# A change to a kernel

A Trainium2 kernel in raw Bass. Each change is traced through the code before it is run; then its result is given, and at the end why.

## The inputs

From the reference program:

~~~python
D_MODEL = 1024
BATCH = 1
SEQ = 512
DEPTH = 1
DEC_BATCH = 8
DEC_SEQ = 8
PAST_LEN = 2048
PAGE_SIZE = 128
CONV_DIM = 512
CONV_WIDTH = 31
N_HEADS = 8
QK_NOPE = 64
QK_ROPE = 32
QK_HEAD = QK_NOPE + QK_ROPE
V_HEAD = 64
Q_LORA = 384
KV_LORA = 256
ROPE_BASE = 10000.0
SCALE = QK_HEAD ** -0.5
Q_BLOCK = 128
D_FF = 2816
EPS = 1e-6
IN_SPLITS = (2 * CONV_DIM,
             2 * CONV_DIM + Q_LORA,
             2 * CONV_DIM + Q_LORA + KV_LORA,
             2 * CONV_DIM + Q_LORA + KV_LORA + QK_ROPE,
             2 * CONV_DIM + Q_LORA + KV_LORA + QK_ROPE + D_MODEL)
IN_COLS = 2 * CONV_DIM + Q_LORA + KV_LORA + QK_ROPE + 2 * D_MODEL
kernel_name = 'macaron_conv_mla_gated_hybrid_step'
~~~

The reference program's inputs, by name, type and shape:

~~~text
x_prompt: float32 [1, 512, 1024]
x_sample: float32 [8, 8, 1024]
cache_ckv: float32 [1, 160, 128, 256]
cache_kpe: float32 [1, 160, 128, 32]
state_conv: float32 [1, 8, 30, 512]
page_table: int32 [8, 16]
norm_ffn1: float32 [1, 1024]
ffn1_w_gu: float32 [1, 1024, 5632]
ffn1_w_down: float32 [1, 2816, 1024]
norm_mix: float32 [1, 1024]
w_in: float32 [1, 1024, 3744]
conv_w: float32 [1, 31, 512]
conv_b: float32 [1, 512]
conv_ln_g: float32 [1, 512]
conv_ln_b: float32 [1, 512]
w_conv_out: float32 [1, 512, 1024]
q_a_norm: float32 [1, 384]
w_uq: float32 [1, 384, 768]
kv_a_norm: float32 [1, 256]
w_uk: float32 [1, 256, 8, 64]
w_uv: float32 [1, 256, 8, 64]
q_head_norm: float32 [1, 96]
k_head_norm: float32 [1, 96]
w_attn_out: float32 [1, 512, 1024]
w_out: float32 [1, 1024, 1024]
norm_ffn2: float32 [1, 1024]
ffn2_w_gu: float32 [1, 1024, 5632]
ffn2_w_down: float32 [1, 2816, 1024]
~~~

## The kernel

This version passes the check below. Parts that the changes do not touch are left out, as marked.

~~~python
from contextlib import ExitStack
import numpy as np
import concourse.bass as bass
from concourse import mybir
F32 = mybir.dt.float32
F32R = mybir.dt.float32r
I32 = mybir.dt.int32
ALU = mybir.AluOpType
ACT = mybir.ActivationFunctionType
AX = mybir.AxisListType.X
ds = bass.ds
P = 128
D = 1024
KD = D // P
TP, NS, DS_ = 512, 8, 8
TS = NS * DS_
T = TP + TS
HALF = T // 2
# ... lines 19 to 22 left out
DFF = 2816
FT = DFF // P
DK = FT // 2
# ... lines 26 to 29 left out
H, DN, DR, DV = 8, 64, 32, 64
DH = DN + DR
QL, KL = 384, 256
# ... lines 33 to 42 left out
HQ = H * DS_
# ... lines 44 to 46 left out
KQ = KN + SQ
RAWS, HIS = 4, 2
PLAIN = (3, 3)
SEVEN = (FT - PLAIN[0], FT - PLAIN[1])
# ... lines 51 to 73 left out
def layer(nc, x_prompt, x_sample, cache_ckv, cache_kpe, state_conv, page_table, w, const, out):
    ctx = ExitStack()
    with ctx:
# ... lines 77 to 89 left out
        ring_at = here(RAWS * DK * P * 4)
        w_rawbuf = place("w_rawbuf", [P, RAWS, DK * P], F32, ring_at)
        w_lobuf = place("w_lobuf", [P, RAWS, DK * P], F32R, ring_at)
        hi_at = cursor[0]
        w_hibuf = keep("w_hibuf", [P, HIS, DK * P], F32R)
# ... lines 95 to 113 left out
        XB = 4 * KD * T
        B0 = A0 + 27264
        A_AT = B0 + 7 * 8 * KH * HALF
        x_hi = place("x_hi", [P, KD, T], F32R, A0)
        x_lo = place("x_lo", [P, KD, T], F32R, A0 + XB)
        a_hi = place("a_hi", [P, FT, T], F32R, A0 + 2 * XB)
        a = place("a", [P, FT, T], F32, A_AT)
        a_lo = place("a_lo", [P, FT, T], F32R, A_AT)
        assert A_AT + 4 * FT * T <= nc.sbuf_usable_end and A0 + 2 * XB + 4 * FT * T <= A_AT, room
# ... lines 123 to 128 left out
        assert kvg_at + 28672 <= B0 and ring_at + 28672 <= hi_at + 8 * DK * P
# ... lines 130 to 160 left out
        v_nat = place("v_nat", [P, PT_TILES, H * DV], F32, ring_at + 8 * DK * P)
        qaT = [place(f"qaT{k}", [P, T], F32, at) for k, at in enumerate((tb_at, sumsq_at, S2 + 22656))]
        cT = place("cT", [P, KL // P, T], F32, S2 + 15104)
        c_new = place("c_new", [TS, KL], F32, hi_at + 4 * DK * P + 4 * KD * P)
# ... lines 165 to 179 left out
        q_pe = place("q_pe", [P, NS, 4, HQ], F32, ring_at + 8 * DK * P)
        q_lat = place("q_lat", [P, KL // P, NS, H, DS_], F32, hi_at + 4 * DK * P)
# ... lines 182 to 185 left out
        kq_lo = [place(f"kq_lo{k}", [P, 2, SQ + KN + SQ], F32R, at) for k, at in enumerate((S2 + 35968, ring_at + 8 * DK * P + 8192))]
        o_all = [place(f"o_all{k}", [P, H, NS, DS_], F32, at) for k, at in enumerate((A0 + 33504, S2 + 38528))]
        assert S2 + 38528 + 4 * H * TS <= S3
        assert S2 + 35968 + 8 * (SQ + KN + SQ) <= S3 and 8192 + 8 * (SQ + KN + SQ) <= 2 * 4 * DK * P
# ... lines 190 to 201 left out
        fold = place("fold", [P, 2, HQ], F32, hi_at + 4 * DK * P + 4 * KD * P + 4 * KL)
# ... lines 203 to 213 left out
        assert 4 * (NP + 1) * 2 * HQ + 8 * PAGE_COLS <= 8 * DK * P and 2 * HI_SLOT + 4 * KL <= 4 * DK * P
        assert 4 * KD * P + 4 * KL + 8 * HQ <= 4 * DK * P and HI_SLOT + 4 * PAGE_COLS <= 3136 and tb_at + 4 * NS * NP + 3136 + 4 <= A0
# ... lines 216 to 230 left out
        assert A_AT + 4 * T * (max(PLAIN) + 1) <= X2
        ps = ctx.enter_context(nc.psum_tensor("ps", [P, 8, 512], F32))
# ... lines 233 to 247 left out
        w_hi_done, w_lo_done, w_used = sem("w_hi_done"), sem("w_lo_done"), sem("w_used")
# ... lines 249 to 251 left out
        x_done = sem("x_done")
# ... lines 253 to 280 left out
        ckv_in, kpe_in = ([[first[b], *both_in[b]] for b in range(2)] for first in (first_ckv_in, first_kpe_in))
# ... lines 282 to 299 left out
        PV_BANK = 5
        V_BANKS = (7, 3, 2, 5)
        def score_tile(i, k0=0):
            bank, at = ((2, 0), (2, P), (3, 0), (4, 0))[i]
            return ps[:, bank, at + k0 * P:at + (i + 1) * P]
        def stage(eng, h):
            for m, (dst, src) in enumerate(((q_head, q_nat), (k_head, k_nat))):
                inv = head_ss[:, m, 0:PT_TILES, ds(h, 1)].broadcast_to([P, PT_TILES, DH])
                ins = eng.tensor_tensor(dst[:, :, :], src[:, 0:PT_TILES, ds(h, 1), :].rearrange("p i h d -> p i (h d)"), inv, ALU.mult)
            ins.then_inc(staged, 1)
        GLU_TAPS, LAT_TAPS, GATE_TAPS, GATE2_TAPS = 4, 5, 5, 4
        AT_LAT = (CT - 1) * GLU_TAPS
        AT_GATE = AT_LAT + (LATC - 1) * LAT_TAPS
        AT_GATE2 = AT_GATE + KD * GATE_TAPS
        AT_LOOP = AT_GATE2 + 4 * GATE2_TAPS
        assert AT_LOOP == (CT - 1) * W
        block = ctx.enter_context(nc.Block())
        stores = [0]
        n_ffn1_up, n_ffn1_down = 0, 2 * PLAIN[0]
        n_glu = n_ffn1_down + 2 * KD
        n_lat = n_glu + 2 * CT
        n_gate = n_lat + LATC
        n_merge = n_gate + 2 * KD
        n_wout = n_merge + KD
        n_ffn2_up = n_wout + KD
        n_ffn2_down = n_ffn2_up + 2 * PLAIN[1]
        q_ffn1_up = 4
        q_glu = q_ffn1_up + 2 * PLAIN[0] + 2
        assert q_glu % 4 == 0 and PLAIN[0] % 2 and PLAIN[1] % 2
        q_state = q_glu + 4
        q_latent = q_glu + 2 * CT + 1
        q_urows = q_latent + LATC
        q_gate = q_urows + 1
        q_rows = q_gate + KD
        q_gate2 = q_rows + NT
        q_cols = q_gate2 + 4
        q_gate3 = q_cols + NT
        q_qkv = q_gate3 + 4
        q_o = q_qkv + 2 * NT
        q_merge = q_o + CT
        q_ffn2_up = q_merge + KD
        assert q_ffn2_up % 4 == 0
        U0 = (0, SEVEN[0])
        def glu_base(j):
            return q_glu if j < 2 else q_glu + 1
        def of(u, m, c):
            return m * u + c if isinstance(u, int) else u[0] * (2 * m) + (m * u[1] + c)
        def set_uses(f, u, b, more):
            return 32 * (f * ((SEVEN[0] + 1 - b) // 2) + more) + (16 * (u - b) if isinstance(u, int) else u[0] * 32 + 16 * (u[1] - b))\
                if isinstance(u, int) else u[0] * 32 + (16 * (u[1] - b) + 32 * (f * ((SEVEN[0] + 1 - b) // 2) + more))
        def unit_sums(f, u, m, c):
            return of(u, m, m * U0[f] + c)
        def dve_lows(f, u, c):
            return unit_sums(f, u, 3, c + 3 * (f + (0 if isinstance(u, int) and u == 0 else 1)))
        def pool_lows(f, u, c):
            return unit_sums(f, u, 3, c - 3 * (f + 1))
        def seven_bank(f, slot):
            return (4 + IN_ORDER.index(slot)) % 8
        def freed_after(t):
            return max(1, -(-(A0 + 2 * XB + 4 * T * (t + 1) - B0) // (8 * KH * HALF)) - 1)
        def wview(name):
            return w[name][0].rearrange("(k p) c -> p k c", p=P)
        def load_chunk(sp, n, r, src, k0, k1, col, width, wait=True):
            if wait:
                sp.wait_ge(w_used, n - (RAWS - 1))
            mid = (k0 + k1) // 2
            dst = w_rawbuf[:, r, 0:(k1 - k0) * width].rearrange("p (k c) -> p k c", c=width)
            for a, b in ((k0, mid), (mid, k1)):
                sp.dma_start(dst[:, a - k0:b - k0, :], src[:, a:b, ds(col, width)]).then_inc(w_in_sem[r], 16)
        def arrived(n, r):
            return 32 * (n // RAWS + 1) if isinstance(n, int) else (n - r) * (32 // RAWS) + 32
        def split_hi(act, n, r, size, free=True):
            act.wait_ge(w_in_sem[r], arrived(n, r))
            if free:
                act.wait_ge(w_used, n - (HIS - 1))
            act.activation(w_hibuf[:, r % HIS, 0:size], w_rawbuf[:, r, 0:size], ACT.Copy).then_inc(w_hi_done, 1)
        def split_lo(pool, n, r, size):
            pool.wait_ge(w_hi_done, n + 1)
            for c in range(4):
                part = slice(c * size // 4, (c + 1) * size // 4)
# ... lines 380 to 394 stand in the diff
                if wait_k:
                    wait_k(k)
                off = (w0 + i) * width
                wh = w_hibuf[:, r % HIS, off:off + width]
                wl = w_lobuf[:, r, off:off + width]
                for j, (a, b) in enumerate(((wh, hi), (wh, lo), (wl, hi))):
                    for h in range(2):
                        mm = pe.matmul(ps[0:width, 2 * s + h, 0:HALF], a, b[:, k, h * HALF:(h + 1) * HALF],
                                       start=first and i == 0 and j == 0,
                                       stop=last and i == len(kts) - 1 and j == 2)
            return mm
        KEY_TILE = LATC - 1
        assert LAT - KEY_TILE * P == DR
        def key_parts(n):
            return w_hibuf[:, n % HIS, 0:2 * KD * DR].rearrange("p (k j c) -> p k j c", j=2, c=DR)
        def key_raw(n):
            return w_rawbuf[:, n % RAWS, 0:KD * DR].rearrange("p (k c) -> p k c", c=DR)
        def sequences(eng, seq):
            seq(0, 0, 1, False, True)
            with eng.Fori(0, NS // 2 - 2) as i:
                seq(i * 2 + 1, 1, i + 1, True, True)
                seq(i * 2 + 2, 0, i + 2, True, True)
            seq(NS - 3, 1, NS // 2 - 1, True, True)
            seq(NS - 2, 0, NS // 2, True, True)
            seq(NS - 1, 1, NS // 2, True, False)
        STACKED = NS - 2
        SOFT = 6
        PAIRS, EARLY_PAIRS = NP // 2, len(c_hi)
        SPLITS = PAIRS + 2
        HIGHS = PAIRS + 2
        LATE_AT = 11
        def stacked(s):
            return not isinstance(s, int) or s <= STACKED
        def page_lo(b, t):
            return c_lo_first[:, t, :] if t < NP // 4 else c_lo[:, b, t, :]
        def pair_made(r, j):
            return r * SPLITS + (EARLY_PAIRS + 1 if j < EARLY_PAIRS else j + 3)
        def high_made(r, j):
            return r * HIGHS + (j + 1 if j < EARLY_PAIRS else j + 3)
        def exp_made(r, half):
            if stacked(r + 1):
                return r * HIGHS + (EARLY_PAIRS + 1 + half)
            return STACKED * HIGHS + (r - STACKED) * 2 + (1 + half)
        PEB = 6
        LN_MEAN, LN_VAR = (NS - 3, 8), (NS - 2, 10)
        THIRD = T // 3
        def at(s, t):
            return (s, t) if isinstance(s, int) else (None, t)
        def kpe_page(s, g):
            return 3 if at(s, g) == (0, 0) else 4 * g + 1
        def ln_parts(s, t):
            for spot in (LN_MEAN, LN_VAR):
                if at(s, t) == spot:
                    return (0, 1)
                if at(s, t - 1) == spot:
                    return (2,)
            return ()
        def y_unit(t):
            return (t + 1) % 3
        def page_banks(t):
            return 2 + 2 * (t % 2)
        def k_cols(b):
            return slice(SQ, KQ) if b == 0 else slice(0, KN)
        def s_cols(b):
            return slice(0, SQ) if b == 0 else slice(KN, KQ)
        def q_cols_of(b):
            return slice(0, SQ) if b == 0 else slice(SQ + KN, KQ + SQ)
        def queries(s):
            return q_lat[:, :, ds(s, 1), :, :].rearrange("p k s h q -> p k (s h q)")
        @block.sync
        def _(sp):
            wv = wview("ffn1_w_gu")
            def load_up(wv, n0, j, jmod, wait=True):
                for g in range(2):
                    r = (n0 + 2 * jmod + g) % RAWS
                    load_chunk(sp, j * 2 + (n0 + g), r, wv, 0, KD, j * P + g * DFF, P, wait)
            def load_down(wd, n0, t, tmod):
                for g in range(2):
                    r = (n0 + 2 * tmod + g) % RAWS
                    load_chunk(sp, t * 2 + (n0 + g), r, wd, g * DK, (g + 1) * DK, t * P, P)
            wc, wo = wview("w_conv_out"), wview("w_attn_out")
            def load_merge(i):
                n = n_merge + i
                sp.wait_ge(w_used, n - (RAWS - 1))
# ... lines 479 to 499 left out
            def load_seven(f, wv, u, b):
                col = of(u, P, PLAIN[f] * P)
                first = isinstance(u, int)
                for slot, k0 in ((GATE1, 0), (GATE2, KH)):
                    if not first or u > 1:
# ... lines 505 to 507 left out
                if not first or u or f:
                    sp.wait_ge(up2_lo, unit_sums(f, u, 1, 0))
                for half, k0 in enumerate((0, KH)):
                    dst = up_block(f, u)[:, half, :].rearrange("p (k c) -> p k c", c=P)
                    sp.dma_start(dst, wv[:, k0:k0 + KH, ds(of(u, P, PLAIN[f] * P + DFF), P)]).then_inc(up_in, 16)
            def load_sevens(f, wv, n_up):
                for j in range(2, PLAIN[f]):
                    load_up(wv, n_up, j, j)
                sp.wait_ge(w_used, n_up + 2 * PLAIN[f])
# ... lines 517 to 521 left out
            def first_down(f, wd, n_down):
                assert n_down % RAWS == 2
                done = 7 * (U0[f] + SEVEN[f] - 2)
                sp.wait_ge(w7_used, done + 4)
                load_chunk(sp, n_down, 2, wd, 0, DK, 0, P)
                sp.wait_ge(w7_used, done + 5)
                load_chunk(sp, n_down + 1, 3, wd, DK, FT, 0, P)
                sp.wait_ge(w7_used, done + 7)
                load_down(wd, n_down, 1, 1)
                with sp.Fori(1, KD // 2) as i:
                    load_down(wd, n_down, i * 2, 0)
                    load_down(wd, n_down, i * 2 + 1, 1)
# ... lines 534 to 617 left out
            sp.wait_ge(w_used, n_merge + KD // 2)
# ... lines 619 to 624 left out
            sp.wait_ge(w_used, n_ffn2_up)
            sp.wait_ge(acc_done, 2 * KD)
            load_sevens(1, wv2, n_ffn2_up)
            first_down(1, wd2, n_ffn2_down)
            yv = out["y_t"].rearrange("(k p) t -> p k t", p=P)
            for t in range(KD - 1):
                sp.wait_ge(x_done, 3 * KD + t + 1)
                sp.dma_start(yv[:, t, :], xT[:, t, :]).then_inc(stored, 16)
            for h in range(2):
                half = slice(h * HALF, (h + 1) * HALF)
                sp.wait_ge(x_done, 4 * KD + h)
# ... lines 636 to 638 left out
        def _(pool):
# ... lines 640 to 660 left out
            def plain_lo(f, n0, first):
                for n in range(first, 4):
                    split_lo(pool, n0 + n, (n0 + n) % RAWS, KD * P)
                pool.wait_ge(plain_lo_done, 2 * f + 2)
                pool.wait_ge(w_used, n0 + 6)
# ... lines 666 to 672 left out
            with pool.Fori(0, KD // 2) as i:
                lo4(i * 4 + n_ffn1_down, n_ffn1_down, DK * P)
# ... lines 675 to 700 left out
            pool.wait_ge(w_used, n_merge)
# ... lines 702 to 781 left out
            with pool.Fori(0, KD // 2) as i:
                lo4(i * 4 + n_ffn2_down, n_ffn2_down, DK * P)
        @block.scalar
        def _(act):
# ... lines 786 to 796 left out
            def x_parts(v, t, c, gain, x_hi=x_hi):
                act.wait_ge(x_done, t + (KD * v + 1))
# ... lines 799 to 814 left out
            def weight_hi(f, u, b, slot):
                if isinstance(u, int) and u == 1:
                    act.wait_ge(w_used, (n_ffn1_up, n_ffn2_up)[f] + 2 * PLAIN[f])
# ... lines 818 to 844 left out
            def hidden_hi(f, t):
                act.wait_ge(w7_used, 7 * (U0[f] + SEVEN[f] - 1) + freed_after(t))
                act.wait_ge(a_made, FT * f + t + 1)
                act.activation(a_hi[:, t, :], a[:, t, :], ACT.Copy).then_inc(ah_done, 1)
            def last_seven(f, n_down):
                u = SEVEN[f] - 1
                act.wait_ge(w7_used, 7 * (U0[f] + u))
                split_hi(act, n_down, n_down % RAWS, DK * P)
                first_part(f, u)
                hidden_hi(f, 0)
                split_hi(act, n_down + 1, (n_down + 1) % RAWS, DK * P)
# ... lines 856 to 858 left out
                for t in range(12, FT):
# ... lines 860 to 872 left out
            for t in range(KD):
                act.wait_ge(x_done, t + 1)
# ... lines 875 to 891 left out
            def down_hi(n0, t, tmod):
                for g in range(2):
                    r = (n0 + 2 * tmod + g) % RAWS
                    split_hi(act, t * 2 + (n0 + g), r, DK * P)
# ... lines 896 to 903 left out
            def up_phase(f, v, n0, q0, n_down):
# ... lines 905 to 930 left out
                last_seven(f, n_down)
# ... lines 932 to 955 left out
            act.wait_ge(w_used, n - (HIS - 1))
# ... lines 957 to 1062 left out
            def soft_act(r, b):
# ... lines 1064 to 1068 left out
                for half in range(2):
                    t = slice(half * NP // 2, (half + 1) * NP // 2)
                    last = half == 1
                    if stacked(r + 1):
                        act.activation(p_two[:, t, 0, :], s_buf[:, b, t, :], ACT.Exp, scale=SCALE)
                        if last:
                            act.activation(p_two[0:TS, NP, 0, :], s_buf[0:TS, b, NP, :], ACT.Exp, scale=SCALE)
                    ins = act.activation(s_buf[:, b, t, :], s_buf[:, b, t, :], ACT.Exp, scale=SCALE)
                    if last:
# ... lines 1078 to 1147 left out
            def next_hi(n):
                split_hi(act, n, n % RAWS, KD * P if n < n_ffn2_down else DK * P)
# ... lines 1150 to 1174 left out
            up_phase(1, 2, n_ffn2_up, q_ffn2_up, n_ffn2_down)
            for t in range(KD - 1):
                down_hi(n_ffn2_down, t + 1, t + 1)
        @block.tensor
        def _(pe):
# ... lines 1180 to 1196 left out
            def first_chunk(n, k):
                pe.wait_ge(xl_done, k + 1)
                pe.wait_ge(w_piece, 4 * n + k // 2 + 1)
                mm = product(pe, n, n, range(k, k + 1), x2_hi, x2_lo, w0=k, first=k == 0, last=k == KD - 1)
                if k == KD - 1:
                    mm.then_inc(w_used, 1)
# ... lines 1203 to 1206 left out
                x_transposes(2)
                x_transposes(3)
                keep_busy(5, ps[:, 1, HALF:HALF + P])
                for k in range(KD):
                    first_chunk(0, k)
                    if k + 4 < KD:
                        x_transposes(k + 4)
                for k in range(KD):
                    first_chunk(1, k)
            def first_rstd():
                pe.wait_ge(const_in, 7 * 16)
                pe.transpose(ps[:, 3, HALF:HALF + NG], gain_rows[:, :], ident[0:NG, 0:NG])
                for c in range(CT):
                    pe.transpose(ps[:, 3, HALF + NG + c * W:HALF + NG + (c + 1) * W], conv_rows[:, c * P:(c + 1) * P], ident[0:W, 0:W])
                pe.wait_ge(x_step, 4)
                pe.wait_ge(ones_done, 1)
                third = T // 3
                for g, (t0, n) in enumerate(X_GROUPS):
                    for b in range(3):
                        a, z = max(t0, b * third), min(t0 + n, (b + 1) * third)
                        if a < z:
                            mm = pe.matmul(stat0[:, b, a - b * third:z - b * third], ones[0:n, :], x_diag[0:n, g, a - t0:z - t0],
                                           start=True, stop=True)
                mm.then_inc(x_rstd, 1)
            def chunk(n, r, q, s, kts, hi, lo, width=P, first=True, last=True, wait_k=None, after_x=None):
                pe.wait_ge(w_lo_done, n + 1)
                if first:
                    pe.wait_ge(unit_read, q - 3)
                if after_x is not None:
                    pe.wait_ge(x_done, after_x)
                product(pe, r, s, kts, hi, lo, width=width, first=first, last=last, wait_k=wait_k)\
                    .then_inc(w_used, 1)
            def sums(v):
                pe.wait_ge(acc_done, KD * v)
                pe.wait_ge(ones_done, 1)
                for b in range(3):
                    mm = pe.matmul(stat[:, b, :], ones[:, :], sumsq[:, b * (T // 3):(b + 1) * (T // 3)], start=True, stop=True)
                mm.then_inc(stat_done, 1)
            def x_ready(v):
                return lambda k: pe.wait_ge(xl_done, KD * v + k + 1)
            def up_pair(n0, q0, j, jmod, wait_k=None, after_x=None, x_hi=x_hi, x_lo=x_lo, norm=None):
                for g in range(2):
                    if g and norm is not None:
                        sums(norm)
                        if (q0 + 1) % 4 >= 2:
                            pe.wait_ge(var_done, 2 * norm - 1)
                    c = 2 * jmod + g
                    chunk(j * 2 + (n0 + g), (n0 + c) % RAWS, j * 2 + (q0 + g), (q0 + c) % 4, range(KD), x_hi, x_lo,
                          wait_k=wait_k if g == 0 else None, after_x=after_x + g if after_x else None)
            def seven_products(f, u, b):
                first = isinstance(u, int) and u == 0
                for p, slot in enumerate(IN_ORDER):
                    if slot == UP2:
                        pe.wait_ge(up2_lo, unit_sums(f, u, 1, 1))
                    elif first:
                        pe.wait_ge(w7_lo, dve_lows(f, 0, FIRST_LOW.index(slot) + 1))
                    elif slot in V_LOW:
                        pe.wait_ge(w7_lo, dve_lows(f, u, V_LOW.index(slot) + 1))
                    else:
                        pe.wait_ge(w7_lo2, pool_lows(f, u, G_LOW.index(slot) + 1))
                    if first:
                        pe.wait_ge(xs_lo, 7 * f + p + 1)
                        if p in (0, 4):
                            pe.wait_ge(unit_read, (q_ffn1_up, q_ffn2_up)[f] + 2 * PLAIN[f] - (0 if p else 2))
                    elif slot == GATE1:
                        pe.wait_ge(part_read, unit_sums(f, u, 1, 0))
                    else:
                        pe.wait_ge(c_done, unit_sums(f, u, 7, (-6, -5, -4, -2, -1, 0)[p - 1]))
                    for k in range(KH):
                        hi, lo = (w7[b][:, slot, j, k * P:(k + 1) * P] for j in range(2))
                        for j, (m, n) in enumerate(((hi, 0), (hi, 1), (lo, 0))):
                            mm = pe.matmul(ps[:, seven_bank(f, slot), 0:HALF], m, xs[:, slot, n, k, :], start=k == 0 and j == 0,
                                           stop=k == KH - 1 and j == 2)
                    mm.then_inc(w7_used, 1)
            def last_down(f, v, n_down, q_up):
                for t in range(KD - 1):
                    for g in range(2):
                        n = n_down + 2 * t + g
                        if t == 1 and g == 0:
                            pe.wait_ge(c_done, 7 * (U0[f] + SEVEN[f]))
# ... lines 1287 to 1300 stand in the diff
                    up_pair(n_up, q_up, 0, 0, x_ready(v), KD * v + KD - 3, norm=v, **x)
                    pe.wait_ge(var_done, 2 * v - 1)
                    up_pair(n_up, q_up, 1, 1, **x)
                else:
                    first_pair()
                    pe.wait_ge(w_lo_done, 3)
                    product(pe, 2, (q_up + 2) % 4, range(0, 1), x2_hi, x2_lo, last=False)
                    first_rstd()
                    product(pe, 2, (q_up + 2) % 4, range(1, KD), x2_hi, x2_lo, w0=1, first=False).then_inc(w_used, 1)
                    chunk(3, 3, q_up + 3, (q_up + 3) % 4, range(KD), x2_hi, x2_lo)
                for n in (4, 5):
                    pe.wait_ge(plain_lo_done, 2 * f + n - 3)
                    pe.wait_ge(unit_read, q_up + n - 3)
                    product(pe, (n_up + n) % RAWS, (q_up + n) % 4, range(KD), x2_hi, x2_lo).then_inc(w_used, 1)
                seven_products(f, 0, 0)
                with pe.Fori(0, (SEVEN[f] - 1) // 2) as i:
                    seven_products(f, (i, 1), 1)
                    seven_products(f, (i, 2), 0)
                pe.wait_ge(c_done, 7 * (U0[f] + SEVEN[f]) - 1)
                if f:
                    last_down(f, v, n_down, q_up)
                    return
                with pe.Fori(0, KD // 4) as i:
                    for c in range(4):
                        for g in range(2):
                            n = n_down + 2 * c + g
                            if c == 1:
                                pe.wait_ge(c_done, 7 * (U0[f] + SEVEN[f]))
                            chunk(i * 8 + n, n % RAWS, q_up + 2 * PLAIN[f], c, range(g * DK, (g + 1) * DK), a_hi, a_lo,
                                  first=g == 0, last=g == 1, after_x=i * 4 + (KD * (v + 1) + c - 3) if g == 0 else None,
                                  wait_k=(lambda k: pe.wait_ge(al_done, FT * f + k + 1)) if c == 0 else None)
            ffn(0, 0, n_ffn1_up, q_ffn1_up, n_ffn1_down)
            pe.wait_ge(const_in, 11 * 16)
            def state_transposes():
                pe.wait_ge(state_in, 16)
                pe.wait_ge(unit_read, q_state - 3)
                s = q_state % 4
                rows = NS // 2 * PRE
                for b in range(2):
                    for c in range(CT):
                        tr = pe.transpose(ps[:, 2 * s + b, c * rows:(c + 1) * rows],
                                          state_rows[:, b, c * P:(c + 1) * P], ident[0:rows, 0:rows])
                tr.then_inc(tr_done, 1)
            up_pair(n_glu, q_glu, 0, 0, x_ready(1), 2 * KD - 3, norm=1)
            pe.wait_ge(var_done, 1)
            for j in range(1, CT):
                up_pair(n_glu, glu_base(j), j, j)
                if j == 1:
                    state_transposes()
            for c in range(KEY_TILE):
                chunk(n_lat + c, (n_lat + c) % RAWS, q_latent + c, (q_latent + c) % 4, range(KD), x_hi, x_lo)
            n, q = n_lat + KEY_TILE, q_latent + KEY_TILE
            pe.wait_ge(w_lo_done, n + 1)
            pe.wait_ge(unit_read, q - 3)
            for k in range(KD):
                both = key_parts(n)[:, k, :, :].rearrange("p j c -> p (j c)")
                for j, x in enumerate((x_hi, x_lo)):
                    for h in range(2):
                        mm = pe.matmul(ps[0:2 * DR, 2 * (q % 4) + h, 0:HALF], both, x[:, k, h * HALF:(h + 1) * HALF],
                                       start=k == 0 and j == 0, stop=k == KD - 1 and j == 1)
            mm.then_inc(w_used, 1)
            pe.wait_ge(ext_done, CT)
            pe.wait_ge(unit_read, q_urows - 3)
            s = q_urows % 4
            for c in range(CT):
                pe.transpose(ps[0:PRE, 2 * s, c * P:(c + 1) * P], ext[:, c, TP:TP + PRE], ident[:, :])
                tr = pe.transpose(ps[0:TS, 2 * s + 1, c * P:(c + 1) * P], u_new[:, c, :], ident[:, :])
            tr.then_inc(tr_done, 1)
            with pe.Fori(0, KD // 4) as i:
                for c in range(4):
                    chunk(i * 4 + (n_gate + c), (n_gate + c) % RAWS, i * 4 + (q_gate + c), (q_gate + c) % 4, range(KD), x_hi, x_lo)
            def four_gates(g0, q0):
                for c in range(4):
                    n, q = n_gate + g0 + c, q0 + c
                    chunk(n, n % RAWS, q, q % 4, range(KD), x_hi, x_lo)
            for i in range(NT):
                n = P if i < PT_TILES else TS
                q = q_rows + i
                s = q % 4
                pe.wait_ge(unit_read, q - 3)
# ... lines 1381 to 1399 left out
            for i in range(NT):
# ... lines 1401 to 1404 left out
                for b in range(2):
                    for k in range(QL // P):
                        mm = pe.matmul(ps[0:n, 2 * s + b, 0:QL], qaT[k][:, i * P:i * P + n], w_uq[:, k, b * QL:(b + 1) * QL],
                                       start=k == 0, stop=k == QL // P - 1)
                mm.then_inc(rows_done, 1)
                s = (q + 1) % 4
                pe.wait_ge(unit_read, q - 2)
                for k in range(KL // P):
                    mm = pe.matmul(ps[0:n, 2 * s, :], cT[:, k, i * P:i * P + n], w_uk[:, k, :], start=k == 0, stop=k == 1)
                mm.then_inc(rows_done, 1)
            pe.wait_ge(unit_read, q_o - 1)
            for i in range(PT_TILES):
                for k in range(KL // P):
                    mm = pe.matmul(ps[:, V_BANKS[i], :], cT[:, k, i * P:(i + 1) * P], w_uv[:, k, :], start=k == 0, stop=k == 1)
                mm.then_inc(rows_done, 1)
# ... lines 1420 to 1445 left out
            def values(h, bank=PV_BANK):
                if not (isinstance(h, int) and h == 0):
                    pe.wait_ge(o_done, h)
                for g, (b0, b1, _) in enumerate(GROUPS):
                    pe.wait_ge(probT_done, h * 3 + (g + 1))
                    for b in range(b0, b1):
                        i, k = blocks[b]
                        mm = pe.matmul(ps[:, bank, i * DV:(i + 1) * DV], probT[:, b, :], v_nat[:, k, ds(h * DV, DV)], start=k == 0, stop=k == i)
                mm.then_inc(pv_done, 1)
# ... lines 1455 to 1497 left out
            for k in range(2):
                for h in range(H):
                    mm = pe.matmul(ps[:, 2 + 2 * k, h * TS:(h + 1) * TS], w_ukT[:, h, k * P:(k + 1) * P], qT_new[:, h, :], start=True, stop=True)
            mm.then_inc(prep_mm, 1)
# ... lines 1502 to 1519 left out
            def soft_pe(r, b):
# ... lines 1521 to 1527 left out
                if stacked(r + 1):
                    for j in range(PAIRS):
                        pe.wait_ge(split_made, pair_made(r, j))
                        for u in range(2):
# ... lines 1532 to 1534 left out
                            mm = pe.matmul(ps[:, 7, 0:KL], two, page_lo(b, t), start=False, stop=False)
                        mm.then_inc(pages_used, 1)
# ... lines 1537 to 1547 left out
                    for k in range(2):
                        mm = pe.matmul(ps[:, 7, k * HQ:(k + 1) * HQ], o_lat[:, k * P:(k + 1) * P], fold_inv[:, :], start=True, stop=True)
                    mm.then_inc(lat_tr, 1)
# ... lines 1551 to 1553 left out
                for t in range(NP):
                    mm = pe.matmul(ps[0:HQ, 7, 0:KL], s_buf[:, b, t, :], c_nat[:, b, t, :], start=t == 0, stop=False)
                    if t % 2:
                        mm.then_inc(pages_used, 1)
# ... lines 1558 to 1580 left out
            def pe_seq(s, b, uses, prev, nxt):
                soft = soft_pe(s - 1, 1 - b) if prev else None
                for pp in range(NP // 2):
# ... lines 1584 to 1592 left out
                    for u in range(2):
# ... lines 1594 to 1608 left out
                        for k in range(2):
                            c = (2 * u + k) * P
                            hi, lo = cT_hi[:, pp % 2, c:c + P], cT_lo[:, pp % 2, c:c + P]
                            if prev and k == 1 and t in ((7, 8, 15) if stacked(s) else (7, 8)):
                                next(soft)
                            for j, (a, m) in enumerate(((hi, kq_hi[:, k]), (lo, kq_hi[:, k]), (hi, kq_lo[k]))):
                                if t == 0 and k == 0 and j == 2:
                                    pe.wait_ge(q_split, s + 1)
                                for half in range(2):
                                    mm = pe.matmul(ps[:, page_banks(t) + half, 0:KQ], a, m[:, half, cols],
                                                   start=k == 0 and j == 0, stop=k == 1 and j == 2)
                        mm.then_inc(page_mm, 1)
# ... lines 1621 to 1634 left out
            def merge_half(t, s, i0, hi, lo, wait_k=None):
                n = n_merge + i0 + t // 2
                pe.wait_ge(w_lo_done, n + 1)
                product(pe, n % RAWS, s, range(CT), hi, lo, w0=(t % 2) * CT, wait_k=wait_k).then_inc(w_used if t % 2 else half_used, 1)
# ... lines 1639 to 1660 left out
            for h in range(H):
                for k in range(2):
                    mm = pe.matmul(ps[0:TS, 6, h * DV:(h + 1) * DV], o_all[k][:, h].rearrange("p s q -> p (s q)"), w_uv[:, k, h * DV:(h + 1) * DV],
                                   start=k == 0, stop=k == 1)
            mm.then_inc(prep_mm, 1)
# ... lines 1666 to 1679 left out
            with pe.Fori(0, KD // 4) as i:
                for c in range(4):
                    chunk(i * 4 + (n_wout + c), (n_wout + c) % RAWS, q_ffn2_up + c, (q_ffn2_up + c) % 4, range(KD), m_hi, m_lo,
                          after_x=i * 4 + (2 * KD + c - 3), wait_k=(lambda k: pe.wait_ge(ml_done, k + 1)) if c == 0 else None)
            ffn(1, 2, n_ffn2_up, q_ffn2_up, n_ffn2_down)
        @block.vector
        def _(dve):
            dve.wait_ge(tr_done, 1)
            dve.tensor_copy(cols[:, G_FFN1:G_FFN1 + KD], ps[:, 3, 0:KD]).then_inc(unit_read, 4)
            def x_low(v, t, c, gain, hi, lo):
                dve.wait_ge(xh_done, t + (KD * v + 1))
                dve.scalar_tensor_tensor(lo[:, ds(t, 1), :], xT[:, ds(t, 1), :], cols[:, ds(t + gain, 1)],
                                         hi[:, ds(t, 1), :].bitcast(F32), op0=ALU.mult, op1=ALU.subtract).then_inc(xl_done, 1)
# ... lines 1693 to 1704 left out
            def weight_sums(f, u, b):
                if isinstance(u, int) and u == 1:
                    dve.wait_ge(w_used, (n_ffn1_up, n_ffn2_up)[f] + 2 * PLAIN[f])
# ... lines 1708 to 1732 left out
            for t in range(KD + 1):
                if t < KD:
                    dve.wait_ge(tr_done, t + 2)
                    dve.tensor_copy(halves(xT[:, t, :]), x_tile(t)).then_inc(x_done, 1)
# ... lines 1737 to 1759 left out
            def plain_scaled(f, n0, q0, j):
                s = (q0 + 2 * j) % 4
                dve.wait_ge(w_used, j * 2 + (n0 + 1))
                if j or f:
                    dve.wait_ge(a_made, FT * f + j)
                scaled(ta[:, :], s).then_inc(unit_read, 1)
                dve.wait_ge(w_used, j * 2 + (n0 + 2))
                scaled(tb[:, :], s + 1).then_inc(unit_read, 3 if j == PLAIN[f] - 1 else 1)
            def plain_hidden(f, q0, j):
                dve.wait_ge(unit_read, j * 2 + (q0 + 2))
                dve.wait_ge(silu_done, PLAIN[0] * f + j + 1)
# ... lines 1771 to 1791 left out
            def combine(f, u, slot):
# ... lines 1793 to 1795 left out
                lo, hi = slice(0, HALF), slice(HALF, T)
                if slot == GATE2:
                    dve.wait_ge(part_read, unit_sums(f, u, 1, 1))
                    dve.wait_ge(a_made, of(u, 1, FT * f + PLAIN[f]))
                    dve.tensor_tensor(ta[:, lo], got, parts[:, 1, :], ALU.add).then_inc(c_done, 1)
# ... lines 1801 to 1805 left out
                elif slot == DIF:
                    dve.wait_ge(c_done, unit_sums(f, u, 7, 3))
                    dve.tensor_tensor(tb[:, hi], got, parts[:, 0, :], ALU.add).then_inc(c_done, 1)
                    dve.tensor_tensor(parts[:, 2, :], got, parts[:, 2, :], ALU.add).then_inc(c_done, 1)
                elif slot == REST:
                    dve.tensor_tensor(ta[:, hi], got, parts[:, 0, :], ALU.add).then_inc(c_done, 1)
                else:
                    dve.wait_ge(c_done, unit_sums(f, u, 7, 5))
                    dve.tensor_tensor(tb[:, lo], got, parts[:, 2, :], ALU.add).then_inc(c_done, 1)
            def hidden(f, u):
                combine(f, u, UP2)
                t = of(u, 1, PLAIN[f])
# ... lines 1818 to 1820 left out
            def seven(f, u, b, nxt, last=None):
                if last is not None:
                    hidden(f, last)
# ... lines 1824 to 1846 left out
            def hidden_low(f, t):
                dve.wait_ge(ah_done, FT * f + t + 1)
                dve.tensor_tensor(a_lo[:, t, :], a[:, t, :], a_hi[:, t, :].bitcast(F32), ALU.subtract).then_inc(al_done, 1)
# ... lines 1850 to 1853 left out
            def up_phase(f, v, n0, q0, gain):
# ... lines 1855 to 1893 left out
                for t in range(5, FT):
                    hidden_low(f, t)
            up_phase(0, 0, n_ffn1_up, q_ffn1_up, G_FFN1)
            def residual(n, t, s, scale):
                dve.wait_ge(w_used, n + 1)
                x2 = halves(xT[:, t, :])
                dve.scalar_tensor_tensor(x2, unit(s), scale, x2, op0=ALU.mult, op1=ALU.add).then_inc(x_done, 1)
# ... lines 1901 to 1944 left out
            for j in range(CT):
# ... lines 1946 to 1948 left out
                dve.wait_ge(w_used, n_glu + 2 * j + 1)
                scaled(ta[:, :], s).then_inc(unit_read, 1)
                dve.wait_ge(w_used, n_glu + 2 * j + 2)
# ... lines 1952 to 1964 left out
            for c in range(LATC):
                rows = P if c < KEY_TILE else 2 * DR
                dve.wait_ge(w_used, n_lat + c + 1)
# ... lines 1968 to 1976 left out
            def gate(g, q):
                dve.wait_ge(w_used, n_gate + g + 1)
# ... lines 1979 to 2281 left out
                        if pp == 6:
                            ln_inverse(0)
                    if not nxt and pp in (1, 2, 4, 5):
                        ln_scale((1, 2, 4, 5).index(pp))
                    if not nxt and pp == 7:
                        y_low(0)
                        y_low(1)
                        y_low(2)
                    for u in range(2):
                        t = 2 * pp + u
                        dve.wait_ge(page_sq, s * NP + (t + 1))
                        dve.tensor_reduce(page_ss[:, t, :], sq[:, u, 0:H * DN].rearrange("p (h d) -> p h d", d=DN), AX, ALU.add).then_inc(page_red, 1)
                        if prev and stacked(s) and t == NP - 2:
                            next(soft)
                    if pp % 2:
                        g = pp // 2
                        dve.wait_ge(pe_scored, s * 4 + (g + 1))
                        dve.wait_ge(scores_copied, s * NP + 4 * (g + 1))
                        sv = s_buf[:, b, 4 * g:4 * g + 4, :]
                        dve.tensor_tensor(sv, ps[:, PEB, 0:4 * HQ].rearrange("p (t n) -> p t n", t=4), sv, ALU.add).then_inc(scores_read, 1)
                    if prev and stacked(s) and pp == 7:
                        next(soft)
                    if at(s, pp) == (NS - 2, 7):
                        ln_inverse(1)
            rope_queries(3).then_inc(prep_copied, 1)
            sequences(dve, dve_seq)
            def product_done(t, i0):
                dve.wait_ge(w_used if t % 2 else half_used, (n_merge if t % 2 else 0) + i0 + t // 2 + 1)
            def y_gate(t):
                product_done(t, 0)
                dve.tensor_tensor(halves(gates[:, t, :]), unit(y_unit(t)), halves(gates[:, t, :]), ALU.mult).then_inc(y_gated, 1)
            tail = soft_dve(NS - 1, 1)
            y_low(3)
            next(tail)
            next(tail)
            next(tail)
            y_gate(0)
            y_gate(1)
            next(tail)
            next(tail)
            y_gate(2)
            next(tail)
            y_gate(3)
            next(tail)
            y_gate(4)
            next(tail)
            y_gate(5)
            dve.wait_ge(prep_mm, 3)
            dve.tensor_copy(o_nat[0:TS, PT_TILES, :], ps[0:TS, 6, :]).then_inc(ready_new, 1)
            y_gate(6)
            y_gate(7)
            for c in range(CT):
                s = (q_o + c) % 4
                dve.wait_ge(oT_h, c + 1)
                dve.tensor_tensor(oT_lo[:, c, 0:TP], ps[:, 2 * s, :], oT_hi[:, c, 0:TP].bitcast(F32), ALU.subtract)
                dve.tensor_tensor(oT_lo[:, c, TP:T], ps[:, 2 * s + 1, 0:TS], oT_hi[:, c, TP:T].bitcast(F32), ALU.subtract).then_inc(unit_read, 1)
            for t in range(KD):
                q = q_merge + t
                if t:
                    dve.wait_ge(ml_done, t)
                product_done(t, KD // 2)
                dve.tensor_tensor(halves(tb[:, :]), unit(q % 4), halves(gates[:, KD + t, :]), ALU.mult).then_inc(unit_read, 1)
                dve.wait_ge(unit_read, q + 1)
                dve.wait_ge(y_gated, t + 1)
                dve.tensor_tensor(ta[:, :], gates[:, t, :], tb[:, :], ALU.add).then_inc(m_sum, 1)
                dve.wait_ge(mh_done, t + 1)
                dve.tensor_tensor(m_lo[:, t, :], ta[:, :], m_hi[:, t, :].bitcast(F32), ALU.subtract).then_inc(ml_done, 1)
            for t in range(KD):
                residual(n_wout + t, t, (q_ffn2_up + t) % 4, 1.0)
                x_low(2, t, t, G_FFN2, x2_hi, x2_lo)
                if t == 0:
                    weight_sums(1, 0, 0)
                if t == 1:
                    last_weight_sum(1, 0, 0)
                    up2_low(1, 0, 0)
                if 2 <= t < 5:
                    for slot in IN_ORDER[2 * t - 4:2 * t - 2]:
                        weight_low(1, 0, 0, slot)
            inverse(2)
            up_phase(1, 2, n_ffn2_up, q_ffn2_up, G_FFN2)
            for t in range(KD - 1):
                residual(n_ffn2_down + 2 * t + 1, t, t % 4, 0.5)
            for h in range(2):
                dve.wait_ge(w_used, n_ffn2_down + 2 * KD - 1 + h)
                half = xT[:, KD - 1, h * HALF:(h + 1) * HALF]
                dve.scalar_tensor_tensor(half, unit((KD - 1) % 4)[:, h], 0.5, half, op0=ALU.mult, op1=ALU.add).then_inc(x_done, 1)
        return
_WEIGHTS = ["norm_ffn1", "ffn1_w_gu", "ffn1_w_down", "norm_mix", "w_in", "conv_w", "conv_b", "conv_ln_g", "conv_ln_b",
            "w_conv_out", "q_a_norm", "w_uq", "kv_a_norm", "w_uk", "w_uv", "q_head_norm", "k_head_norm", "w_attn_out",
            "w_out", "norm_ffn2", "ffn2_w_gu", "ffn2_w_down"]
_DATA = ["x_prompt", "x_sample", "cache_ckv", "cache_kpe", "state_conv", "page_table"]
_OUTS = {"y_t": (D, T), "ckv_p": (1, 1, TP, KL), "kpe_p": (1, 1, TP, DR),
         "conv_p": (1, 1, PRE, C), "ckv_s": (1, NS, DS_, KL), "kpe_s": (1, NS, DS_, DR), "conv_s": (1, NS, PRE, C)}
def kernel(**inputs):
    import concourse.bacc as bacc
    from concourse.bass_utils import run_bass_kernel_spmd
    nc = bacc.Bacc("TRN2", target_bir_lowering=False, num_devices=1)
    arrays, drams = {}, {}
    for name, a in [(n, inputs[n]) for n in _DATA + _WEIGHTS] + list(constants().items()):
        a = np.ascontiguousarray(a)
        arrays[f"in_{name}"] = a
        drams[name] = nc.dram_tensor(f"in_{name}", a.shape, mybir.dt.from_np(a.dtype), kind="ExternalInput").ap()
    outs = {n: nc.dram_tensor(f"out_{n}", s, F32, kind="ExternalOutput").ap() for n, s in _OUTS.items()}
    layer(nc, *[drams[n] for n in _DATA], drams, drams, outs)
    r = run_bass_kernel_spmd(nc, [arrays], core_ids=[0])
    rows = np.ascontiguousarray(np.asarray(r.results[0]["out_y_t"]).T)
    return (rows[None, 0:TP], rows[TP:T].reshape(NS, DS_, D), *(r.results[0][f"out_{n}"] for n in list(_OUTS)[1:]))
~~~

## The check

Each version is built for the chip and then run in the instruction-level simulator with its race detector on. The run must end, and the outputs must be finite and agree with the reference within bounds. A version can fail by a data race, a semaphore race, a deadlock, NaN or inf, wrong values, a read of memory that it has not written, or a refusal by the build. The simulator fills memory that was never written with NaN and refuses most reads of bytes that still belong to an earlier tile. The race detector takes semaphore waits and drains, with what follows from them, as order. Queue order serves between TensorE's matmuls and transposes, except in the row-tile case below; on another engine it does not order a compute instruction's write after an earlier compute instruction's read, whatever the distance. It also counts as data races, when nothing orders them, two engines on one PSUM bank and 32-partition quadrant, reads included; two matmuls from different row tiles of one tiling mode into one bank and quadrant; and two Pool instructions in which different Q7 cores both read or both write the same 16 partitions, the cores being counted from each operand's start partition. A wait on an engine's compute instruction covers its earlier compute instructions. Most reads of SBUF or PSUM bytes last written under another tensor's name are refused, padding included.

## Change 1, to the kernel above

~~~diff
--- before.py
+++ after.py
@@ -380,15 +380,14 @@
                 ins = pool.tensor_tensor(w_lobuf[:, r, part], w_rawbuf[:, r, part],
                                          w_hibuf[:, r % HIS, part].bitcast(F32), ALU.subtract)
             ins.then_inc(w_lo_done, 1)
-        def half_product(pe, r, s, h, kts, hi, lo, first, last):
+        def half_product(pe, r, s, h, kts, hi, lo):
             for i, k in enumerate(kts):
                 off = i * P
                 wh = w_hibuf[:, r % HIS, off:off + P]
                 wl = w_lobuf[:, r, off:off + P]
                 for j, (a, b) in enumerate(((wh, hi), (wh, lo), (wl, hi))):
                     mm = pe.matmul(ps[:, 2 * s + h, 0:HALF], a, b[:, k, h * HALF:(h + 1) * HALF],
-                                   start=first and i == 0 and j == 0,
-                                   stop=last and i == len(kts) - 1 and j == 2)
+                                   start=False, stop=i == len(kts) - 1 and j == 2)
             return mm
         def product(pe, r, s, kts, hi, lo, width=P, w0=0, first=True, last=True, wait_k=None):
             for i, k in enumerate(kts):
@@ -1287,14 +1286,11 @@
                         chunk(n, n % RAWS, q_up + 2 * PLAIN[f], t % 4, range(g * DK, (g + 1) * DK), a_hi, a_lo,
                               first=g == 0, last=g == 1, after_x=KD * (v + 1) + t - 3 if g == 0 else None,
                               wait_k=(lambda k: pe.wait_ge(al_done, FT * f + k + 1)) if t == 0 else None)
-                t = KD - 1
-                n = n_down + 2 * t
+                n = n_down + 2 * KD - 2
+                chunk(n, n % RAWS, q_up + 2 * PLAIN[f], (KD - 1) % 4, range(DK), a_hi, a_lo, last=False, after_x=KD * (v + 1) + KD - 4)
                 pe.wait_ge(w_lo_done, n + 2)
-                pe.wait_ge(x_done, KD * (v + 1) + t - 3)
                 for h in range(2):
-                    for g in range(2):
-                        mm = half_product(pe, (n + g) % RAWS, t % 4, h, range(g * DK, (g + 1) * DK), a_hi, a_lo, first=g == 0, last=g == 1)
-                    mm.then_inc(w_used, 1)
+                    half_product(pe, (n + 1) % RAWS, (KD - 1) % 4, h, range(DK, FT), a_hi, a_lo).then_inc(w_used, 1)
             def ffn(f, v, n_up, q_up, n_down):
                 x = dict(x_hi=x2_hi, x_lo=x2_lo)
                 if v:
~~~

### Trace

1. Hunks in order.
   - Hunk 1 rewrites `half_product`. The parameters `first` and `last` go, every matmul now has `start=False`, and `stop` falls on the last k with j == 2. It touches PSUM bank `2 * s + h`, `w_hibuf`, `w_lobuf`, `a_hi` and `a_lo`.
   - Hunk 2 rewrites the last output tile of `last_down`. The loop of two halves by two k-groups becomes one `chunk` over `range(DK)` with `last=False`, covering both halves, then two `half_product` calls over `range(DK, FT)`. It touches banks 6 and 7, `w_lo_done`, `unit_read`, `x_done` and `w_used`.

2. Arguments of the new calls. Both callers of `half_product` shown lie in `last_down`, and the new call passes seven positional arguments plus `pe`'s place: `pe, r, s, h, kts, hi, lo`. This matches the new signature. The new `chunk` call passes `n, n % RAWS, q_up + 2 * PLAIN[f], (KD - 1) % 4, range(DK), a_hi, a_lo`, with `first` left at True. Slot s is 7 % 4 = 3, so the banks are 6 and 7, as before. The operands keep the shapes of the removed code: 128 columns of stationary operand and HALF = 288 columns of output, inside one 512-word bank. Closed.

3. Is each weight offset right? `product` uses `off = (w0 + i) * width` with w0 = 0 and i from 0 to 10, on slot r = n % 4. `first_down` asserts `n_down % RAWS == 2`, so n = n_down + 14 gives r = 0, and n + 1 gives r = 1. The halves use `off = i * P` on slot 1 with k = 11..21. The `w_hibuf` slots are r % 2 = 0 and 1. So g = 0 reads rows 0..10 and g = 1 reads rows 11..21, the same pairing as the removed loop. Closed.

4. Could the accumulation go wrong under `start=False`? In `product`, `start=first and i == 0 and j == 0` holds for h = 0 and for h = 1, so bank 6 and bank 7 each get one starting matmul. The Trainium skill's page on PSUM says that such a matmul clears the has_written bits over its whole bank and the quadrants written and overwrites, and that later ones without the flag add where the bit is set. The starting matmul writes all 288 columns on 128 partitions, so the halves add onto the g = 0 sums in the same columns. Queue order serves between these TensorE matmuls. The arithmetic alone closes.

5. Waits before the chunk, by number. `chunk` waits `w_lo_done` at n + 1, then `unit_read` at q - 3 with q = q_up + 6, a value that the earlier tiles already waited for with the same q, then `x_done` at `KD * (v + 1) + KD - 4` = 24 + 4 = 28. The removed line waited for `KD * (v + 1) + t - 3` = 24 + 7 - 3 = 28. Tile 3 used the same banks, and x_done 28 means its residual has been read: 24 after the w_out residuals, plus tiles 0 to 3. The later `pe.wait_ge(w_lo_done, n + 2)` stands before the halves. None of these depends on something the new code delays, since the producers of chunk n + 1 wait for `w_used` at n + 1 - (HIS - 1) = n = n_down + 14, which tile 6 gives. No cycle appears; a deadlock is closed.

6. Increments of `w_used`. Removed code: `mm.then_inc(w_used, 1)` once per half. Tiles 0 to 6 give 14, so the count was n_down + 14, then n_down + 15 when half 0 was whole and n_down + 16 when half 1 was whole. New code: `chunk` itself ends in `.then_inc(w_used, 1)`, whatever `last` is. The counts are now n_down + 15 after g = 0, n_down + 16 after half 0, and n_down + 17 after half 1. One increment is extra. Does any waiter depend on the exact position?

7. The waiter on the vector engine, unchanged by the diff:
   `dve.wait_ge(w_used, n_ffn2_down + 2 * KD - 1 + h)` gives n_down + 15 for h = 0 and n_down + 16 for h = 1. Then `dve.scalar_tensor_tensor(half, unit((KD - 1) % 4)[:, h], 0.5, half, ...)` reads slot 3, half h.
   - The base is checked against an earlier tile: `residual(n_ffn2_down + 2 * t + 1, ...)` waits for n + 1, so t = 6 waits for n_down + 14. This agrees with 14 increments, so the base is n_down.
   - For h = 0 the wait is met by the chunk's own increment, when only k = 0..10 are summed in bank 6. The tensor engine then issues 33 matmuls (11 k by 3) into bank 6 for half 0, on partitions 0..127. The vector read of bank 6 has no order with them.
   - For h = 1 the wait at n_down + 16 is met by half 0. The next 33 matmuls write bank 7 while the vector engine reads bank 7. Unordered again.

8. Does something else hold the vector engine back? Between the tile-6 residual and the two last reads there is no other wait in the printed loop; the only gate is `w_used`. The wait at n_down + 15 is satisfied by an instruction that precedes the bank-6 writes, and the tensor engine's next wait is for `w_lo_done`, which the vector read does not feed. So no path from the half matmuls to the read exists, nor from the read to the matmuls. The PSUM page warns that the hardware does not arbitrate between a TensorE write and a VectorE read on one bank and quadrant; the check counts that as a data race too.

9. Remaining consumers of `w_used` late in the kernel. The scalar engine's last wait is for n_down + 14, for chunk n_down + 15, met before the extra increment. The loads of the last slots wait for n_down + 15 - 3 = n_down + 12, so they are unaffected. All increments come from one engine in order, so no wait can be met by competing increments; a semaphore race is closed.

10. Weighing. The vector engine's last two reads are released one increment early, each against matmuls still writing its bank. The pair is unordered on every schedule, so the race detector should report it. Wrong values in tile 7 of `y_t` (part of the sum over k = 11..21 missing) would be the consequence, ranked after the race. Deadlock and refusal by the build have no support in the printed lines. The forecast is a data race on PSUM bank 6 between the `half_product` matmuls and the vector engine's final residual.

Verdict before the run: it fails with a data race (chance of passing: 3 in 100).

### Result

The version failed with a data race.

~~~text
PsumBankConflict: PSUM bank conflict (core 0): DVE READ(ps) and the earlier PE WRITE(ps) both use PSUM bank 6, partitions 0-31, and nothing orders them: the earlier instruction is PE instruction #10718 and engine DVE is only synchronized with PE instructions through #10714.
Prior Instruction I-13116 :  PE Matmult out=[dt.float32@ps_set+3072:[[4096, 128], [1, 288]]] in=[dt.float32r@a_hi_67_set+6912:[[12672, 128], [1, 288]], dt.float32r@w_hibuf_52_set+1536:[[2816, 128], [1, 128]]] start_tensor_calc=False stop_tensor_calc=False tile_size=(128, 128) tile_position=(0, 0) 
Current Instruction I-16044 : DVE TensorScalarPtr wait:S[w_used]>=89 out=[dt.float32@xT_49_set+4032:[[4608, 128], [1, 288]]] in=[dt.float32@ps_set+3072:[[4096, 128], [1, 288]], 0.5, dt.float32@xT_49_set+4032:[[4608, 128], [1, 288]]] op0=AluOpType.mult reverse0=False op1=AluOpType.add reverse1=False apply_transpose=False is_tensor_scalar_addr=False is_scalar_tensor_tensor=True is_tensor_tensor_scan=False negate_second_output=False  update:S[x_done]++1
~~~

## Trying a fix

Steps 6 and 7 found this. The wait `S[w_used]>=89` is n_down + 15, so n_down is 74. The new `chunk` supplies that count before the `ps` writes to bank 6 that follow. Both final waits must count one more, 90 and 91.

~~~diff
--- before.py
+++ after.py
@@ -2359,5 +2359,5 @@
                 residual(n_ffn2_down + 2 * t + 1, t, t % 4, 0.5)
             for h in range(2):
-                dve.wait_ge(w_used, n_ffn2_down + 2 * KD - 1 + h)
+                dve.wait_ge(w_used, n_ffn2_down + 2 * KD + h)
                 half = xT[:, KD - 1, h * HALF:(h + 1) * HALF]
                 dve.scalar_tensor_tensor(half, unit((KD - 1) % 4)[:, h], 0.5, half, op0=ALU.mult, op1=ALU.add).then_inc(x_done, 1)
~~~

The vector engine reads bank 6 at 90, which half 0 gives, and bank 7 at 91, which half 1 gives; the matmuls of half 1 touch only bank 7. The tensor engine gives 74 + 17 = 91 in all, so both waits end. No other printed wait reaches past 88. A left-out wait on the old final count is the small remaining risk, as `start=False` in both halves continues sums that the chunk has started. Chance of passing: 96 in 100.

The patched version passed the check.

The run confirms that waits of 90 and 91 close the fault in the simulator; the patched version was not run on a chip. The patch cures it: each read now follows the last matmul of its own half, and half 1's matmuls may still overlap the read of bank 6. Nothing of the change is given up. Another place was the tensor side: `product` without the increment, behind the waits that `chunk` makes.

## Why change 1 failed

A semaphore wait on a count that a compute instruction brings orders a reader after that instruction and its engine's earlier compute instructions, not after the later ones. Before the change, each half's one increment sat on its last matmul, so each count meant a finished bank. `chunk` always increments, which shifted that meaning. On a chip the early read can miss products, and the skill's PSUM page says that such a meeting of TensorE write and VectorE read raises `PSUM_COLLISION` with wrong data.

The trace in hindsight. Step 6 decided it by counting the extra increment, and step 7 carried it to the unchanged wait. Step 2 has a slip: "seven positional arguments plus `pe`'s place" is false, since the call passes seven with `pe` among them, as the signature takes. The counts 14, 15, 16 and 17 above `n_ffn2_down` hold, as does 28 for `x_done`. The result settles half 0; the half 1 race in step 7 was not reported separately, and the patched version's wait of 91 removes it as well. The deciding steps rest on printed lines, apart from `unit`, whose body is left out; the side checks in steps 5 and 9 also lean on `lo4`, whose body is left out too.

To carry over. When a matmul group that signalled once per result is split through a helper that increments by itself, recount the semaphore after every piece and compare each consumer's wait with the count at which its own PSUM bank is finished.
